# A change to a kernel

A Trainium2 kernel in raw Bass. Each change is traced through the code before it is run; then its result is given, and at the end why.

## The inputs

From the reference program:

~~~python
D_MODEL = 1024
BATCH = 1
SEQ = 256
DEPTH = 2
N_HEADS_A = 8
HEAD_DIM_A = 64
KV_LATENT = 256
IDX_HEADS = 8
IDX_DIM = 64
TOPK_MAX = 256
Q_BLOCK = 128
SSM_D_INNER = 1024
SSM_HEADS = 16
SSM_HEAD_DIM = SSM_D_INNER // SSM_HEADS
SSM_GROUPS = 2
SSM_STATE = 128
SSM_CONV = 4
SSM_CHUNK = 128
SC_WIDTH = D_MODEL
SC_CONV = 3
D_FF = -(-8 * D_MODEL // (3 * 256)) * 256
EPS = 1e-6
A_SIZES = (N_HEADS_A * HEAD_DIM_A, KV_LATENT, IDX_HEADS * IDX_DIM, IDX_DIM, IDX_HEADS)
B_SIZES = (SSM_D_INNER, SSM_D_INNER + 2 * SSM_GROUPS * SSM_STATE, SSM_HEADS)
D_IN_EVEN = sum(A_SIZES) + sum(B_SIZES)
D_OUT_EVEN = N_HEADS_A * HEAD_DIM_A + SSM_D_INNER
DEPTH_2 = 1
NORM_EPS = 1e-6
HG_HEADS = 4
HG_KDIM = 128
HG_VDIM = 128
HG_CHUNK = 64
HG_WIDTH = HG_HEADS * HG_KDIM
ATT_GROUPS = ((128, 1), (512, 4), (2048, 16))
ATT_N_GROUPS = 3
ATT_HEADS_PER_GROUP = 4
ATT_HEAD_DIM = 64
ATT_BLOCK = 128
ATT_WIDTH = ATT_N_GROUPS * ATT_HEADS_PER_GROUP * ATT_HEAD_DIM
PEER_HEADS = 8
def setup_inputs(seed=0):
    out = dict(first_inputs(seed))
    for name, value in second_inputs(seed + 1).items():
        if name != "x":
            out[name + "_2"] = value
    return out
def setup_inputs(seed=0):
    import zlib
    import numpy as np
    out = dict(_drawn_inputs(seed))
    spreads = {}
    factors = {'l0_kv_norm': 4.246,
     'l1_ffn_norm': 2.712,
     'norm1_g_2': 2.761,
     'hg_norm_g_2': 13.186,
     'hg_lb_logits_2': 43.493,
     'q_norm_g_2': 6.319,
     'k_norm_g_2': 25.147,
     'norm2_g_2': 24.288}
    for name, (base, spread) in spreads.items():
        noise = np.random.default_rng([zlib.crc32(name.encode()), seed]).standard_normal(out[name].shape)
        drawn = base * np.exp(spread * noise) if base else spread * noise
        out[name] = __import__('jax').numpy.asarray(drawn.astype(out[name].dtype))
    for name, factor in factors.items():
        out[name] = (out[name] * factor).astype(out[name].dtype)
    return out
~~~

## The kernel

This version passes the check below. Parts that the changes do not touch are left out, as marked.

~~~python
from contextlib import ExitStack
import concourse.bass as bass
import numpy as np
from concourse import mybir
ALU = mybir.AluOpType
ACT = mybir.ActivationFunctionType
AX = mybir.AxisListType
F32 = mybir.dt.float32
F32R = mybir.dt.float32r
U32 = mybir.dt.uint32
P = 128
S = 256
NT = S // P
D = 1024
KC = D // P
FF = 2816
FC = FF // P
EPS = 1e-6
UNIT = 1024
SLOTS = 4
HALF = UNIT // 2
HSLOTS = 4
AHEAD = 2
H_A, DH_A, KV = 8, 64, 256
TOPK = 64
SSM_H, SSM_G, SSM_R, SSM_P = 16, 2, 8, 64
NSMALL = H_A + SSM_H
HEAD_GROUPS = 6
HG_H, HG_C = 4, 64
GROUPS = 3
DILATION = (1, 4, 16)
DH_B = 64
PEER_H, PEER_K, NKEYS = 8, 16, 128
GATED = 56
EARLY = NKEYS - GATED
BUILD_ITERS = 2
BUILD_UNITS = GATED // BUILD_ITERS
PICKED = 32
T = S - PICKED
LANES = P // PICKED
FETCH = 3
GROUPS_OF_4 = T // 4
BUILD_GROUPS = GROUPS_OF_4 // BUILD_ITERS
assert BUILD_UNITS == BUILD_GROUPS
PICK_GROUPS = [7 + 5 * s // 2 for s in range(20)]
PICK_UNITS = [2 + (13 * s) // 5 for s in range(PICKED - 20)] + [37 + (8 * s) // 3 for s in range(PICKED)]
FETCH_UNITS = {PICK_GROUPS[s - FETCH] + 3: s for s in range(FETCH, 20 + FETCH) if PICK_GROUPS[s - FETCH] + 3 < GATED}
STAGED = 3
SPILL_LAG = 5
BACK = 8
BIG = 1e30
MARK = -3e38
VEC = {}
_n = 0
for _name, _w in (("attn_norm", 8), ("ffn0_norm", 8), ("conv_norm", 8), ("ffn1_norm", 8),
                  ("norm1", 8), ("norm2", 8), ("ssm_norm", 8), ("xbc_w", 48), ("xbc_b", 12),
                  ("sc_w", 24), ("hg_norm", 1), ("lb", 8), ("q_norm", 1), ("k_norm", 1), ("final_norm", 8)):
    VEC[_name] = (_n, _n + _w)
    _n += _w
NVEC = _n
ROW = {}
_n = 0
for _name, _w in (("kv_norm", KV), ("A_log", SSM_H), ("dt_bias", SSM_H), ("D", SSM_H)):
    ROW[_name] = (_n, _n + _w)
    _n += _w
NROW = _n
LATE_SCALE = (0, 1, 2, 3, 5, 6)
SUMS_BEFORE = {1: 0, 2: 1, 3: 2, 5: 3, 6: 5}
SCALED_SUMS = (1, 2, 3)
NTH = {0: 0, 1: 1, 2: 2, 3: 3, 6: 4}
class Phase:
    def __init__(self, name, iters, units, first):
        assert iters == 1 or units % SLOTS == 0
        self.name, self.iters, self.units, self.first = name, iters, units, first
def pipeline_phases(name, n, m, up):
    iters = (n - 1) // m
    left = n - iters * m
    return [(f"{name}_head", 1, up), (f"{name}_loop", iters, m * (up + 1)),
            (f"{name}_tail", 1, (left - 1) * (up + 1) + 1)]
def stream_phases():
    out = [("l0_index", 1, 8),
           ("l0_feature", 1, 16),
           ("l0_z", 1, KC),
           ("l0_out", 1, 12)]
    out += pipeline_phases("ffn0", FC, 4, 2)
    out += pipeline_phases("sc", KC, 2, 3)
    out += pipeline_phases("ffn1", FC, 4, 2)
    out += [("l2_token", 1, KC + 2),
            ("l2_mix", 1, 24),
# ... lines 90 to 96 stand in the diff
        phases[name] = Phase(name, iters, units, first)
        first += iters * units
    return phases, first
PHASES, NUNITS = stream_phases()
def loop_turns(n, m, q):
    return len(range(q, n, m))
X_BANKS = (6, 7, 2, 3, 6, 7, 2, 3, 6, 7, 6, 7)
def bank_turns():
    out = []
    def norm(n):
        out.extend((f"hT{n}_{j}", (4, 6, 5, 7)[j], 1) for j in range(4))
    def attention(name, n, logit_banks, at, pt, o):
        for i in range(n + 2):
            if i < n:
                for b in range(logit_banks[i]):
                    out.append((f"{name}_s{i}_{b}", at[i % len(at)] + b, 1))
            if 1 <= i <= n:
                for b in range(logit_banks[i - 1]):
                    out.append((f"{name}_pT{i - 1}_{b}", pt + b, 1))
            if i >= 2:
                out.append((f"{name}_o{i - 2}", o[i % len(o)], 1))
    norm(0)
    out += [("rb0", 7, 1), ("idx0", 0, 1), ("idx1", 1, 1), ("idx2", 2, 1), ("ckv0", 3, 1), ("ckv1", 4, 1)]
    out += [("small", 5, 1), ("q0", 6, 1), ("q1", 7, 1)]
    out += [("il0", 0, 1), ("il1", 1, 1), ("il2", 2, 1), ("il3", 5, 1)]
    out += [("cT", 3, 1), ("KT0", 4, 1), ("KT1", 3, 1), ("il4", 0, 1), ("il5", 1, 1), ("V0", 4, 1), ("V1", 3, 1)]
    for i in range(HEAD_GROUPS):
        out += [(f"dsa_s{i}", 0, 1), (f"dsa_pT{i}", 4, 1)]
    out += [("dsa_o0", 5, 1), ("dsa_o1", 5, 1)]
    out += [(f"xu{u}", X_BANKS[u], 1) for u in range(12)]
    out += [("acs", 1, 1), ("BT", 1, 1), ("cb", 0, 1), ("ab0", 3, 1), ("xsT0", 1, 1), ("xsT2", 2, 1)]
    out += [("ab1", 0, 1), ("ab4", 4, 1), ("ab5", 5, 1)]
    out += [("z_0", 2, 1), ("z_2", 3, 1), ("z_1", 6, 1), ("z_3", 7, 1)]
    out += [("xsT1", 1, 1), ("xsT3", 0, 1), ("ab2", 4, 1), ("ab3", 5, 1), ("st0", 1, 1), ("st1", 0, 1)]
    out += [("yd0", 1, 1), ("oT0", 0, 1), ("ab6", 4, 1), ("ab7", 5, 1), ("yd2", 0, 1), ("yo0", 1, 1)]
    out += [("yd1", 1, 1), ("oT1", 0, 1), ("yd3", 0, 1), ("yo1", 1, 1)]
    out += [("acc0_0", 4, 1), ("acc0_2", 5, 1), ("acc0_1", 2, 1), ("acc0_3", 3, 1)]
    out += [("yT0", 0, 1), ("yT1", 1, 1), ("yT2", 6, 1), ("yT3", 7, 1)]
    for n, name, chunks in ((1, "ffn0", FC), (2, "sc", KC), (3, "ffn1", FC)):
        norm(n)
        out += [(f"rb{n}", 7, 1)]
        out += [(f"acc{n}_{k}", k, 1) for k in range(4)]
        m = 2 if name == "sc" else 4
        if name != "sc":
            for b in range(2):
                out += [(f"{name}_gate{b}", 4 + 2 * b, chunks // 2), (f"{name}_up{b}", 5 + 2 * b, chunks // 2)]
        else:
            out += [(f"{name}_up{q}", 4 + q, loop_turns(chunks, m, q)) for q in range(m)]
            out += [(f"{name}_gate{q}", 6 + q, loop_turns(chunks, 2, q)) for q in range(2)]
    norm(5)
    out += [("rb5", 7, 1)]
    out += [(f"tok_{k}", k, 1) for k in range(4)] + [("tok4", 4, 1), ("tok5", 5, 1)]
    out += [(f"mix{p}", 4 + p, 3) for p in range(4)] + [(f"gates{p}", 4 + p, 4) for p in range(2)]
    out += [("same0", 2, 1), ("same1", 3, 1), ("nssk0", 0, 1), ("nssk1", 1, 1), ("nssk2", 2, 1)]
    out += [("A0", 3, 1), ("A1", 0, 1), ("ksT0", 1, 1), ("ksT1", 2, 1), ("kv0", 3, 1), ("kv1", 0, 1), ("kv2", 1, 1)]
    out += [("ssqq", 2, 1), ("ho0", 7, 1), ("ho1", 7, 1), ("hss0", 7, 1), ("hss1", 7, 1)]
    attention("dil", NT * 4, [1, 2] * 4, (0,), 2, (6,))
    out += [("ybT", 4, 1)]
    for j in range(4):
        out += [(f"bra{j}", j % 2, 1), (f"brb{j}", 2 + j % 2, 1)]
    out += [(f"acc5_{k}", 4 + k, 1) for k in range(4)]
    norm(6)
    out += [("rb6", 2, 1)]
    out += [("pq0", 0, 2), ("pq1", 1, 2)]
    out += [(f"ps{j}", j % 4, 1) for j in range(8)]
    out += [(f"early{q}", 4 + q, EARLY // 4) for q in range(4)]
    out += [("sel0", 0, 1), ("sel1", 1, 1), ("iota", 1, 1)]
    out += [(f"G{q}", (0, 2, 3, 7)[q], GROUPS_OF_4 // 4) for q in range(4)]
    out += [(f"build{q}", 4 + q, loop_turns(GATED, 3, q)) for q in range(3)]
    out += [(f"acc6_{k}", (4, 5, 0, 2, 3, 1, 7, 6)[k], 1) for k in range(8)]
    out += [(f"picked_rows{k}", (4, 0, 5, 2)[k], 1) for k in range(4)]
    return out
ANNOUNCED_ELSEWHERE = ("idx", "ckv", "q0", "q1", "xu", "z_", "acc", "ffn0_", "sc_", "ffn1_", "tok", "mix",
                       "gates", "pq", "early", "build", "iota")
def count_turns():
    used, full, at = [0] * 8, [0] * 8, {}
    for name, bank, iters in bank_turns():
        at[name] = (bank, used[bank], full[bank])
# ... lines 175 to 179 left out
def build(nc, stream, x, vec, row, row2, kv_w, br_w, key_w, u_rows, v_rows, gain_row, spill, out):
# ... lines 181 to 185 left out
    with ctx:
# ... lines 187 to 225 left out
        class Plan:
            def __init__(self, at=0):
                self.at = at
            def take(self, size, split=None, **k):
                v = arena[:, self.at:self.at + size]
                self.at += size
                assert self.at <= ARENA, self.at
# ... lines 233 to 258 left out
        assert a.at <= ARENA - D
# ... lines 260 to 280 left out
        assert b.at <= ARENA - UNIT
# ... lines 282 to 300 left out
        assert c.at <= GATED * T
        G = arena[:, 0:NKEYS * T].rearrange("p (i t) -> p i t", t=T)
        copies = arena[:, NKEYS * T:NKEYS * T + D]
        fetched = arena[:, NKEYS * T + D:NKEYS * T + (1 + FETCH) * D].rearrange("p (b f) -> p b f", b=FETCH)
        assert NKEYS * T + (1 + FETCH) * D <= ARENA
        expert_sum = copies
# ... lines 307 to 310 left out
        pick_rms = rows[:, 4 * PICKED:4 * PICKED + 1]
# ... lines 312 to 336 left out
        def ev(name):
            if name not in events:
                events[name] = sem(name)
            return events[name]
        def number(phase, e, i=0, k=1, more=0):
# ... lines 342 to 346 left out
        def turn_of(phase, e, i=0, more=0):
# ... lines 348 to 350 left out
        def unit_in(phase, e, i=0):
# ... lines 352 to 356 left out
        def unit_used(phase, e, i=0):
# ... lines 358 to 381 left out
        class Chain:
# ... lines 383 to 390 left out
            def leave(self, iters):
                assert self.n - self.start == self.per, (self.n - self.start, self.per)
# ... lines 393 to 422 left out
            return v.rearrange("p (n f) -> p n f", f=head_group(i)[2])
        DIL_WIDTHS = [GROUPS * P * (i % NT + 1) for i in range(NT * 4)]
        block = ctx.enter_context(nc.Block())
        @block.sync
        def _(sp):
            for t in range(NT):
                sp.dma_start(X[:, t, :], x[t * P:(t + 1) * P, :]).then_inc(ev("x_loaded"), 16)
            spill_late = []
            def copy_last_tokens():
                sp.wait_ge(ev("h_scaled"), 4)
                sp.dma_start(fetched[:, 0, :], gain_row.partition_broadcast(P)).then_inc(ev("copies_in"), 16)
                for g in range(LANES):
                    lanes = slice(g * PICKED, (g + 1) * PICKED)
                    sp.dma_start(copies[lanes, :], X[last_tokens, 1, :]).then_inc(ev("copies_in"), 16)
                    sp.dma_start(pick_rms[lanes, :], stat[last_tokens, 7:8]).then_inc(ev("copies_in"), 16)
            def spread_picks():
                sp.wait_ge(ev("pick_index"), 1)
                for g in range(LANES):
                    lanes = slice(g * PICKED, (g + 1) * PICKED)
                    sp.dma_start(pick_index[lanes, :], index_u[last_tokens, lanes]).then_inc(ev("pick_index_in"), 16)
                    sp.dma_start(pick_gate[lanes, :], SEL[last_tokens, 1, 2, lanes]).then_inc(ev("pick_gate_in"), 16)
            def spill_one(n):
                sp.wait_ge(*read_out(f"build{n % 3}", n // 3))
                sp.dma_start(spill[n], stage[:, n % STAGED, :]) \
                    .then_inc(ev(f"spilled{n % STAGED}"), 16)
            def back_one(n):
                sp.dma_start(back[:, n % BACK, :], spill[n]).then_inc(ev(f"back{n % BACK}_in"), 16)
            for p in PHASES.values():
                if p.iters == 1:
                    for e in range(p.units):
                        if p.first + e >= SLOTS:
                            sp.wait_ge(split[slot(p.name, e)], turn_of(p.name, e))
                        sp.dma_start(ring[:, slot(p.name, e), :], stream[p.first + e]) \
                            .then_inc(loaded[slot(p.name, e)], 16)
                    if p.name == "l0_index":
                        sp.dma_start(kvw, kv_w).then_inc(ev("kv_w_loaded"), 16)
                elif p.name == "peer_build":
                    for n in range(GATED):
                        i, e = n // BUILD_UNITS, n % BUILD_UNITS
                        sp.wait_ge(split[slot(p.name, e)], turn_of(p.name, e, i))
                        sp.dma_start(ring[:, slot(p.name, e), :], stream[p.first + n]) \
                            .then_inc(loaded[slot(p.name, e)], 16)
                        if n >= SPILL_LAG:
                            spill_one(n - SPILL_LAG)
                    for n in range(GATED - SPILL_LAG, GATED):
                        spill_late.append(n)
                elif p.name == "peer_rest":
                    for n in range(GATED):
                        i, e = n // 4, n % 4
                        sp.wait_ge(split[slot(p.name, e)], turn_of(p.name, e, i))
                        sp.dma_start(ring[:, slot(p.name, e), :], stream[p.first + n]) \
                            .then_inc(loaded[slot(p.name, e)], 16)
                        if n > SLOTS and n - SLOTS + BACK - 1 < GATED:
                            sp.wait_ge(ev("reweighed"), n - SLOTS)
                            back_one(n - SLOTS + BACK - 1)
                elif p.name == "peer_late":
                    for n in range(EARLY):
                        i, e = n // 4, n % 4
                        sp.wait_ge(split[slot(p.name, e)], turn_of(p.name, e, i))
                        sp.dma_start(ring[:, slot(p.name, e), :], stream[p.first + n]) \
                            .then_inc(loaded[slot(p.name, e)], 16)
                        if spill_late:
                            spill_one(spill_late.pop(0))
                        if n == EARLY - BACK - 2:
                            for b in range(STAGED):
                                sp.wait_ge(ev(f"spilled{b}"), 16 * loop_turns(GATED, STAGED, b))
                            sp.wait_ge(*full("G3", GROUPS_OF_4 // 4 - 1))
                        if EARLY - BACK - 2 <= n < EARLY - 2:
                            back_one(n - (EARLY - BACK - 2))
                else:
                    with sp.Fori(0, p.iters) as i:
                        for e in range(p.units):
                            sp.wait_ge(split[slot(p.name, e)], turn_of(p.name, e, i))
# ... lines 496 to 505 stand in the diff
                sp.dma_start(out[t * P:(t + 1) * P, h * HALF:(h + 1) * HALF],
                             X[:, t, h * HALF:(h + 1) * HALF]).then_inc(stored, 16)
            sp.wait_ge(stored, 16 * 4)
        @block.gpsimd
        def _(pool):
            chain = Chain(pool, pool_chain)
            chain(nc.gpsimd.memset(ones[:], 1.0))
            nc.gpsimd.affine_select(ident[:], ones[:], [[-1, P]], ALU.is_equal, 0.0, 0, 1) \
                .then_inc(ev("ident_made"), 1)
            pool.dma_start(rows[:], row.partition_broadcast(P)).then_inc(ev("rows_loaded"), 16)
            chain(nc.gpsimd.tensor_scalar(zblk[:], ones[:], 0.0, None, ALU.mult))
            chain(nc.gpsimd.memset(epst[:], EPS))
            chain(nc.gpsimd.memset(eps64[:], DH_B * EPS))
            chain(nc.gpsimd.affine_select(tri, ones[:], [[1, P]], ALU.is_ge, 0.0, 0, -1))
            chain(nc.gpsimd.memset(block64, 0.0))
            chain(nc.gpsimd.memset(block64[0:64, 0:64], 1.0))
            chain(nc.gpsimd.memset(block64[64:128, 64:128], 1.0))
            chain(nc.gpsimd.memset(lower, 0.0))
            chain(nc.gpsimd.memset(lowerm, 0.0))
            chain(nc.gpsimd.affine_select(lower, lower, [[-1, 2 * P]], ALU.is_ge, -BIG, P, 1))
            chain(nc.gpsimd.affine_select(lowerm, lowerm, [[-1, 2 * P]], ALU.is_ge, -BIG, P, 1))
            chain(nc.gpsimd.tensor_scalar(lowerm, lowerm, -BIG, None, ALU.add))
            chain(nc.gpsimd.affine_select(band, lower, [[1, 2 * P]], ALU.is_ge, -BIG, 0, -1))
            nc.gpsimd.iota(iota128[:], [[1, P]], 0, 0,
                           allow_small_or_imprecise_dtypes=True).then_inc(ev("consts_made"), 1)
            def split_unit(phase, e, i=0):
                for k in range(2):
                    hs = half_slot(phase, e, k)
                    pool.wait_ge(*half_rounded(phase, e, i, k))
                    nc.gpsimd.tensor_tensor(w_lo[:, hs, :], ring[:, slot(phase, e), k * HALF:(k + 1) * HALF],
                                            w_hi[:, hs, :].bitcast(F32), ALU.subtract) \
                        .then_inc(split[slot(phase, e)] if k else first_split, 1)
            def fetch(s):
                if s == 0:
                    pool.wait_ge(ev("copies_made"), 1)
                    pool.wait_ge(ev("pick_index_in"), 16 * LANES)
                if s >= FETCH:
                    pool.wait_ge(ev("pick_used"), s - FETCH + 1)
                k = s % PICKED
                nc.gpsimd.indirect_dma_start(fetched[:, s % FETCH, :], None, (u_rows if s < PICKED else v_rows),
                                             bass.IndirectOffsetOnAxis(pick_index[:, k:k + 1], 0)) \
                    .then_inc(ev(f"fetched{s % FETCH}"), 16)
            def make_selector():
                pool.wait_ge(ev("copies_made"), 1)
                chain(nc.gpsimd.memset(selector[:], 0.0))
                into = selector[:, P - PICKED:P]
                for g in range(LANES):
                    chain(nc.gpsimd.tensor_tensor(into, into, ident[:, g * PICKED:(g + 1) * PICKED], ALU.add))
                pool.sem_inc(ev("selector_made"), 1)
            for p in PHASES.values():
                if p.name in ("peer_late", "peer_rest"):
                    continue
                if p.name == "peer_build":
                    begun = 0
                    for n in range(GATED):
                        split_unit(p.name, n % BUILD_UNITS, n // BUILD_UNITS)
                        if n == 1:
                            for s in range(FETCH):
                                fetch(s)
                            begun = FETCH
                        if n in FETCH_UNITS:
                            assert FETCH_UNITS[n] == begun
                            fetch(begun)
                            begun += 1
                    make_selector()
                    for s in range(begun, 2 * PICKED):
                        fetch(s)
                elif p.iters == 1:
                    for e in range(p.units):
                        split_unit(p.name, e)
                        if p.name == "l2_gates" and e == 12:
                            pool.wait_ge(ev("ya_ready"), 1)
                            pool.dma_start(branch_w, br_w).then_inc(ev("branch_loaded"), 16)
# ... lines 579 to 588 left out
        def _(pe):
# ... lines 590 to 1118 left out
            def experts():
# ... lines 1120 to 1140 left out
                for phase, at in (("peer_early0", 0), ("peer_early1", PHASES["peer_early0"].iters)):
# ... lines 1142 to 1159 left out
                for i in range(BUILD_ITERS):
                    for g in range(BUILD_GROUPS):
                        scatter(g, i)
                        c = i * BUILD_UNITS + g
                        pe.wait_ge(*before_turn(f"build{c % 3}", c // 3))
                        feature_apart(bank(f"build{c % 3}"), "peer_build", g, i, n=T)
                def late_unit(n):
                    phase, at = ("peer_late", n) if n < EARLY else ("peer_rest", n - EARLY)
# ... lines 1168 to 1216 left out
        def _(act):
# ... lines 1218 to 1584 left out
            def experts():
# ... lines 1586 to 1608 left out
                before_last = 4 * PHASES["peer_early0"].iters
                for u in range(EARLY):
                    phase, at = ("peer_early0", u) if u < before_last else ("peer_early1", u - before_last)
# ... lines 1612 to 1627 left out
                activated(EARLY - 1)
# ... lines 1629 to 1632 left out
                act.wait_ge(ev("pick_index_in"), 16 * LANES)
                act.wait_ge(ev("pick_gate_in"), 16 * LANES)
                for n in range(GROUPS_OF_4):
# ... lines 1636 to 1640 left out
                    follow("peer_build", g, i)
# ... lines 1642 to 1647 left out
                    act.wait_ge(*unit_used("peer_build", g, i))
# ... lines 1649 to 1652 left out
                def late_half(n, half):
                    if n < NKEYS:
                        phase, at = ("peer_late", n) if n < EARLY else ("peer_rest", n - EARLY)
                        round_unit(phase, at % 4, at // 4, (half,))
                def late_step(n):
                    phase, at = ("peer_late", n) if n < EARLY else ("peer_rest", n - EARLY)
                    nxt = n + 1
                    act.wait_ge(*(unit_used(phase, at % 4 - 1, at // 4) if at else
                                  unit_used("peer_build", BUILD_UNITS - 1, BUILD_ITERS - 1) if n == 0 else
                                  unit_used("peer_late", 3, EARLY // 4 - 1)))
                    if nxt >= EARLY:
                        act.wait_ge(ev("reweighed"), nxt - EARLY + 1)
                    A(A_hi[:, nxt % 2, 0:T], chunk(GATED + nxt if nxt < EARLY else nxt - EARLY),
# ... lines 1666 to 1699 left out
        def _(dve):
# ... lines 1701 to 2158 left out
                    for h in range(HG_H):
                        cols = slice(h * P, (h + 1) * P)
                        ins = V.scalar_tensor_tensor(ST[:, n, cols], ST[:, n - 1, cols],
                                                     lbt[:, 32 + 4 * h + n:33 + 4 * h + n], bank(f"kv{n}")[:, cols],
                                                     ALU.mult, ALU.add)
                    ins.then_inc(*frees(f"kv{n}"))
                dve.wait_ge(*full("ssqq"))
                for t in range(NT):
                    ins = V.tensor_scalar(qn[:, 12 * t:12 * t + 12], bank("ssqq")[:, 12 * t:12 * t + 12],
                                          stat[:, 4 + t:5 + t], None, ALU.mult)
                ins.then_inc(*frees("ssqq"))
                for p in (10, 11):
                    mix_scaled(p)
                dve.wait_ge(ev("q_rms"), 1)
                chain(V.reciprocal(qn[:], qn[:]))
                for t in range(NT):
                    chain(V.tensor_scalar(qn[:, 12 * t:12 * t + 12], qn[:, 12 * t:12 * t + 12],
                                          stat[:, 6 + t:7 + t], None, ALU.mult))
                def parts(i):
                    t, h = i % 2, i // 2
                    w, at = (t + 1) * P, t * GROUPS * P
                    out = [[], []]
                    for g in range(GROUPS):
                        col = t * 12 + 4 * g + h
                        out[g * w // 512].append(((g * w) % 512, g * w, w, qn[:, col:col + 1],
                                                  masks[:, at + g * w:at + (g + 1) * w]))
                    return [segments for segments in out if segments]
                mg = MG.rearrange("p (c t) -> p c t", t=S)
                b2 = lambda n: bank(n)[:].rearrange("p (c t) -> p c t", t=S)
                def recurrent_gated(j):
                    dve.wait_ge(ev("gate_sig"), j + 1)
                    dve.wait_ge(*full(f"bra{j}"))
                    V.tensor_tensor(mg[:, 2 * j:2 * j + 2, :], b2(f"bra{j}"), F2[:, 24 + 2 * j:26 + 2 * j, :],
                                    ALU.mult).then_inc(*frees(f"bra{j}"))
                for i in range(NT * 4 + 2):
                    if i < 8:
                        scaled("l2_gates", i, f"gates{i % 2}", i // 2, 24 + 2 * i).then_inc(*frees(f"gates{i % 2}"))
                    attention_step("dil", i, LG1, DIL_WIDTHS, parts,
                                   lambda i: YB[:, i % 2, (i // 2) * 64:(i // 2 + 1) * 64])
                    if i < 2:
                        dve.wait_ge(*full(f"hss{i}"))
                        V.tensor_scalar(HT[:, i * 512:(i + 1) * 512], bank(f"hss{i}")[:], 1.0 / 128, EPS,
                                        ALU.mult, ALU.add).then_inc(*frees(f"hss{i}"))
                        dve.wait_ge(*read_out(f"hss{i}"))
                        dve.sem_inc(ev("hss_ms"), 1)
                    if i == 1:
                        dve.wait_ge(ev("mix_silu"), 2)
                        chain(V.scalar_tensor_tensor(h4(HG), h4(HG), vcol("hg_norm"), F2[:, 20:24, :], ALU.mult,
                                                     ALU.mult))
                    if i in (2, 3):
                        half = slice((i - 2) * 512, (i - 1) * 512)
                        dve.wait_ge(ev("hss_rms"), 1)
                        chain(V.reciprocal(HT[:, half], HT[:, half]))
                    if i == 4:
                        V.tensor_tensor(YA, HG, HT, ALU.mult).then_inc(ev("ya_ready"), 1)
                    if i == NT * 4:
                        recurrent_gated(0)
                recurrent_gated(1)
                for j in range(4):
                    c2 = slice(2 * j, 2 * j + 2)
                    dve.wait_ge(*full(f"brb{j}"))
                    V.tensor_tensor(F2[:, 32 + 2 * j:34 + 2 * j, :], b2(f"brb{j}"), F2[:, 32 + 2 * j:34 + 2 * j, :],
                                    ALU.mult).then_inc(*frees(f"brb{j}"))
                    dve.wait_ge(*read_out(f"bra{j}"))
                    dve.wait_ge(*read_out(f"brb{j}"))
                    chain(V.tensor_tensor(mg[:, c2, :], mg[:, c2, :], F2[:, 32 + 2 * j:34 + 2 * j, :], ALU.add))
                    chain(V.tensor_copy(h_hi[:, c2, :], mg[:, c2, :]))
                    V.tensor_tensor(h_lo[:, c2, :], mg[:, c2, :], h_hi[:, c2, :].bitcast(F32),
                                    ALU.subtract).then_inc(ev("merged"), 1)
                    if j < 2:
                        recurrent_gated(j + 2)
                add_to_residual(5, "l2_out", 7)
            def experts():
                chain(V.tensor_copy(iota16, iota128[:, 0:16]))
# ... lines 2233 to 2239 stand in the diff
                        V.tensor_tensor(hidden, hidden, chunk(GATED + u), ALU.add).then_inc(ev("early_sum"), 1)
                        emitted.append(u)
                for t in range(NT):
                    for h in range(PEER_H):
                        for k in range(2):
                            dve.wait_ge(*read_out(f"ps{4 * t + 2 * (h // 4) + k}"))
                            s, v = PS[:, t, h, k, :], T16[:, t, h, k, :]
                            at = ((t * PEER_H + h) * 2 + k) * 16
                            idx = I16[:, at:at + 16].bitcast(U32)
                            chain(V.max(v[:, 0:8], s))
                            chain(V.max_index(idx[:, 0:8], v[:, 0:8], s))
                            chain(V.match_replace(PW, v[:, 0:8], s, MARK))
                            chain(V.max(v[:, 8:16], PW))
                            chain(V.max_index(idx[:, 8:16], v[:, 8:16], PW))
                            summed_early(1)
                        chain(V.tensor_tensor(CAND.rearrange("p (i j) -> p i j", i=16),
                                              T16[:, t, h, 0, :].unsqueeze(2).broadcast_to([P, 16, 16]),
                                              T16[:, t, h, 1, :].unsqueeze(1).broadcast_to([P, 16, 16]), ALU.add))
                        v, idx = TS[:, t, h, :], PU[:, t, h * 16:(h + 1) * 16].bitcast(U32)
                        chain(V.max(v[:, 0:8], CAND))
                        chain(V.max_index(idx[:, 0:8], v[:, 0:8], CAND))
                        summed_early(1)
                        chain(V.match_replace(CW, v[:, 0:8], CAND, MARK))
                        chain(V.max(v[:, 8:16], CW))
                        chain(V.max_index(idx[:, 8:16], v[:, 8:16], CW))
                    chain(V.tensor_copy(SEL[:, t, 2, 0:PEER_H], TS[:, t, :, 0]))
                    V.tensor_tensor(TS[:, t, :, :], TS[:, t, :, :],
                                    SEL[:, t, 2, 0:PEER_H].unsqueeze(2).broadcast_to([P, PEER_H, 16]),
                                    ALU.subtract).then_inc(ev("top_diff"), 1)
                    half = slice(t * 256, (t + 1) * 256)
                    chain(V.tensor_copy(IF[:, t, :, :, :].rearrange("p h k c -> p (h k c)"),
                                        I16[:, half].bitcast(U32)))
                    chain(V.tensor_scalar(PU2[:, 0, :].bitcast(U32), PU[:, t, :].bitcast(U32), 4, None,
# ... lines 2273 to 2283 stand in the diff
                            chosen = psum[n % 3][:].rearrange("p (f a) -> p f a", a=16)
                            chain(V.tensor_tensor(chosen, places[:, k, 32 * n:32 * n + 32].unsqueeze(2)
                                                  .broadcast_to([P, 32, 16]),
                                                  iota16.unsqueeze(1).broadcast_to([P, 32, 16]), ALU.is_equal))
                            c4 = chosen.rearrange("p (h c) a -> p h c a", h=2)
                            chain(V.tensor_tensor(c4, c4, IF[:, t, two, k, :].unsqueeze(2)
                                                  .broadcast_to([P, 2, 16, 16]), ALU.mult))
                            chain(V.tensor_reduce(SEL[:, t, k, 32 * n:32 * n + 32], chosen, AX.X, ALU.add))
                            summed_early(1)
                for t in range(NT):
                    dve.wait_ge(ev("top_exp"), t + 1)
                    chain(V.tensor_reduce(PF[:, 0, 0:PEER_H], TS[:, t, :, :], AX.X, ALU.add))
                    chain(V.reciprocal(PF[:, 1, 0:PEER_H], PF[:, 0, 0:PEER_H]))
                    V.tensor_tensor(SEL[:, t, 2, :].rearrange("p (h c) -> p h c", h=PEER_H), TS[:, t, :, :],
                                    PF[:, 1, 0:PEER_H].unsqueeze(2).broadcast_to([P, PEER_H, 16]),
                                    ALU.mult).then_inc(ev("chosen"), 1)
# ... lines 2300 to 2313 stand in the diff
                    if s == 0:
                        dve.wait_ge(ev("copies_made"), 1)
                    if s == PICKED:
                        dve.wait_ge(ev("pick_gelu"), 1)
                        dve.wait_ge(ev("pick_gate_in"), 16 * LANES)
                        chain(V.tensor_tensor(pick_weight, pick_act, pick_gate, ALU.mult))
                    dve.wait_ge(ev(f"fetched{s % FETCH}"), 16 * (s // FETCH + 1))
                    if s < PICKED:
                        ins = V.scalar_tensor_tensor(b, b, 1.0, copies, ALU.mult, ALU.mult,
                                                     accum_out=pick_act[:, k:k + 1])
                    elif s == PICKED:
                        dve.wait_ge(ev("pick_used"), PICKED)
                        ins = V.tensor_scalar(expert_sum, b, pick_weight[:, 0:1], None, ALU.mult)
                    else:
                        dve.wait_ge(ev("pick_used"), s)
                        ins = V.scalar_tensor_tensor(expert_sum, b, pick_weight[:, k:k + 1], expert_sum, ALU.mult,
                                                     ALU.add)
                    ins.then_inc(ev("pick_used"), 1)
                def one_hots(n):
                    if n >= 2:
                        dve.wait_ge(*full(f"G{(n - 2) % 4}", (n - 2) // 4))
                    for k in range(4):
                        tok = 4 * n + k
                        V.tensor_scalar(OH1[:, n % 2, k, :], iota, selT[:, 0, tok:tok + 1],
                                        selT[:, 2, tok:tok + 1], ALU.is_equal, ALU.mult)
                    second = selT[:, 1, 4 * n:4 * n + 4]
                    V.tensor_tensor(OH2[:, n % 2, :, :], iota.unsqueeze(1).broadcast_to([P, 4, P]),
                                    second.unsqueeze(2).broadcast_to([P, 4, P]),
                                    ALU.is_equal).then_inc(ev("one_hot"), 1)
                def weigh(n):
                    name = f"G{n % 4}"
                    dve.wait_ge(*full(name, n // 4))
                    dve.wait_ge(ev("gates_copied"), n + 1)
                    a4 = G[:, GATED:NKEYS, 4 * n:4 * n + 4]
                    V.tensor_tensor(a4, a4, bank(name)[:].rearrange("p (t k) -> p k t", t=4)[:, GATED:NKEYS, :],
                                    ALU.mult).then_inc(*frees(name))
                def summed_build(n):
                    i, g = n // BUILD_GROUPS, n % BUILD_GROUPS
                    dve.wait_ge(*unit_used("peer_build", g, i))
                    dve.wait_ge(ev("build_low"), n + 1)
# ... lines 2354 to 2361 stand in the diff
                    summed_build(n - 2)
                    if n in PICK_GROUPS:
                        pick(PICK_GROUPS.index(n))
                V.memset(mx8[:], 0.0).then_inc(*frees("iota"))
                weigh(GROUPS_OF_4 - 2)
                summed_build(GROUPS_OF_4 - 2)
                weigh(GROUPS_OF_4 - 1)
                for q in range(4):
                    dve.wait_ge(*read_out(f"G{q}", GROUPS_OF_4 // 4 - 1))
                def split_unit(phase, e, i=0, halves=range(2)):
                    for k in halves:
                        hs = half_slot(phase, e, k)
                        dve.wait_ge(*half_rounded(phase, e, i, k))
                        V.tensor_tensor(w_lo[:, hs, :], ring[:, slot(phase, e), k * HALF:(k + 1) * HALF],
                                        w_hi[:, hs, :].bitcast(F32), ALU.subtract) \
                            .then_inc(split[slot(phase, e)] if k else first_split, 1)
                def low(n):
                    dve.wait_ge(ev("late_high"), n + 1)
                    V.tensor_tensor(A_lo[:, n % 2, 0:T], chunk(GATED + n if n < EARLY else n - EARLY),
                                    A_hi[:, n % 2, 0:T].bitcast(F32), ALU.subtract).then_inc(ev("late_act"), 1)
                def reweigh(c):
                    b = back[:, c % BACK, :]
                    dve.wait_ge(ev(f"back{c % BACK}_in"), 16 * (c // BACK + 1))
                    V.tensor_tensor(G[:, c, :], G[:, c, :], b, ALU.mult).then_inc(ev("reweighed"), 1)
                last = PHASES["peer_build"].iters - 1
                for k in range(2):
                    dve.wait_ge(*half_split("peer_build", BUILD_UNITS - 1, last, k))
                split_unit("peer_late", 0)
                low(0)
                summed_build(GROUPS_OF_4 - 1)
                split_unit("peer_late", 1)
                def split_late(n, half):
                    if n < NKEYS:
                        phase, at = ("peer_late", n) if n < EARLY else ("peer_rest", n - EARLY)
                        split_unit(phase, at % 4, at // 4, (half,))
                for n in range(NKEYS):
                    if n + 1 < NKEYS:
                        low(n + 1)
                    if n:
                        split_late(n + 1, 1)
                    if n in (EARLY - 4, EARLY - 3):
                        reweigh(n + 4 - EARLY)
                    if n >= EARLY and n - EARLY + 2 < GATED:
                        reweigh(n - EARLY + 2)
                    if n in PICK_UNITS:
                        pick(20 + PICK_UNITS.index(n))
                    split_late(n + 2, 0)
                for k in range(KC):
                    dve.wait_ge(ev("features_summed"), k + 1)
                    b = bank(f"acc6_{k}")
                    V.tensor_copy(by_feature[:, k, :], b[:, 0:T]).then_inc(ev("features_copied"), 1)
                    dve.wait_ge(ev("features_copied"), k + 1)
                    V.tensor_tensor(by_feature[:, k, :], by_feature[:, k, :], b[:, T:2 * T],
                                    ALU.add).then_inc(*frees(f"acc6_{k}"))
                    dve.wait_ge(*read_out(f"acc6_{k}"))
                    dve.sem_inc(ev("by_feature"), 1)
                for k in (0, 2, 1, 3):
                    t, cols = k // 2, slice(k % 2 * HALF, (k % 2 + 1) * HALF)
                    dve.wait_ge(*full(f"picked_rows{k}"))
                    V.tensor_tensor(X[:, t, cols], X[:, t, cols], bank(f"picked_rows{k}")[:],
                                    ALU.add).then_inc(*frees(f"picked_rows{k}"))
            dve.wait_ge(ev("vecs_loaded"), 16)
            final = vecs[:, VEC["final_norm"][0]:VEC["final_norm"][1]]
            chain(V.tensor_tensor(final, final, vecs[:, VEC["norm1"][0]:VEC["norm1"][1]], ALU.mult))
            norm_late(0, "attn_norm", 1)
            mixer0()
            norm_late(1, "ffn0_norm", 2)
            ffn(1, "ffn0")
            norm_late(2, "conv_norm", 3)
            short_conv()
            norm_late(3, "ffn1_norm", 4)
            ffn(3, "ffn1")
            norm_final(5)
            mixer2()
# ... lines 2436 to 2455 left out
def _layout(a):
# ... lines 2457 to 2484 left out
    assert len(stream) == NUNITS, (len(stream), NUNITS)
# ... lines 2486 to 2510 left out
~~~

## The check

Each version is built for the chip and then run in the instruction-level simulator with its race detector on. The run must end, and the outputs must be finite and agree with the reference within bounds. A version can fail by a data race, a semaphore race, a deadlock, NaN or inf, wrong values, a read of memory that it has not written, or a refusal by the build. The simulator fills memory that was never written with NaN and refuses most reads of bytes that still belong to an earlier tile.

## Change 1, to the kernel above

~~~diff
--- before.py
+++ after.py
@@ -90,7 +90,7 @@
             ("l2_gates", 1, 16),
             ("l2_out", 1, 8),
             ("peer_q", 2, 4)]
-    out += [("peer_early0", EARLY // 4 - 2, 4), ("peer_early1", 2, 4), ("peer_build", BUILD_ITERS, BUILD_UNITS),
+    out += [("peer_early0", EARLY // 4 - 1, 4), ("peer_early1", 1, 4), ("peer_build", BUILD_ITERS, BUILD_UNITS),
             ("peer_late", EARLY // 4, 4), ("peer_rest", GATED // 4, 4)]
     phases, first = {}, 0
     for name, iters, units in out:
@@ -496,10 +496,10 @@
                             sp.dma_start(ring[:, slot(p.name, e), :],
                                          stream[bass.ds(i * p.units + (p.first + e), 1), :, :]
                                          .rearrange("u p f -> p (u f)")).then_inc(loaded[slot(p.name, e)], 16)
-                    if p.name == "peer_early0":
-                        copy_last_tokens()
-                    if p.name == "peer_early1":
-                        spread_picks()
+                if p.name == "peer_early0":
+                    copy_last_tokens()
+                if p.name == "peer_early1":
+                    spread_picks()
             for k in (0, 2, 1, 3):
                 t, h = k // 2, k % 2
                 sp.wait_ge(*read_out(f"picked_rows{k}"))
@@ -2233,7 +2233,7 @@
                 emitted = []
                 def summed_early(n):
                     for u in range(len(emitted), min(len(emitted) + n, EARLY)):
-                        phase, at = ("peer_early0", 0) if u < EARLY - 8 else ("peer_early1", EARLY - 8)
+                        phase, at = ("peer_early0", 0) if u < EARLY - 4 else ("peer_early1", EARLY - 4)
                         dve.wait_ge(*unit_used(phase, u % 4, (u - at) // 4))
                         dve.wait_ge(ev("early_low"), u + 1)
                         hidden = bank(f"early{u % 4}")[:, 0:T]
@@ -2273,11 +2273,13 @@
                                           ALU.logical_shift_right))
                     chain(V.tensor_scalar(PU2[:, 1, :].bitcast(U32), PU[:, t, :].bitcast(U32), 15, None,
                                           ALU.bitwise_and))
+                    summed_early(1)
                     for n in range(4, 8):
                         dve.wait_ge(*read_out(f"ps{n}"))
                     places = psum[3][:, 0:256].rearrange("p (k f) -> p k f", k=2)
                     chain(V.tensor_copy(places.rearrange("p k f -> p (k f)"),
                                         PU2.rearrange("p k f -> p (k f)").bitcast(U32)))
+                    summed_early(1)
                     for k in range(2):
                         for n in range(4):
                             two = slice(2 * n, 2 * n + 2)
@@ -2300,14 +2302,11 @@
                     dve.wait_ge(ev("chosen"), t + 1)
                 chain(V.scalar_tensor_tensor(index_f, SEL[:, 1, 0, :], float(NKEYS), SEL[:, 1, 1, :], ALU.mult, ALU.add))
                 V.tensor_copy(index_u, index_f).then_inc(ev("pick_index"), 1)
-                summed_early(EARLY - 8 - len(emitted))
+                assert len(emitted) == EARLY - 4
                 for t in range(NT):
                     dve.wait_ge(*read_out(f"sel{t}"))
                 iota = bank("iota")[:, 0:P]
                 chain(V.tensor_copy(iota, iota128[:]))
-                dve.wait_ge(ev("copies_in"), 16 * (1 + 2 * LANES))
-                V.scalar_tensor_tensor(copies, copies, pick_rms, fetched[:, 0, :], ALU.mult,
-                                       ALU.mult).then_inc(ev("copies_made"), 1)
                 def pick(s):
                     b = fetched[:, s % FETCH, :]
                     k = s % PICKED
@@ -2354,8 +2353,13 @@
                     hidden = bank(f"build{n % 3}")[:, 0:T]
                     V.tensor_tensor(hidden, hidden, stage[:, n % STAGED, :], ALU.add).then_inc(ev("build_sum"), 1)
                 one_hots(0)
+                summed_early(1)
                 one_hots(1)
-                summed_early(8)
+                summed_early(1)
+                dve.wait_ge(ev("copies_in"), 16 * (1 + 2 * LANES))
+                V.scalar_tensor_tensor(copies, copies, pick_rms, fetched[:, 0, :], ALU.mult,
+                                       ALU.mult).then_inc(ev("copies_made"), 1)
+                summed_early(2)
                 for n in range(2, GROUPS_OF_4):
                     one_hots(n)
                     weigh(n - 2)
~~~

### Trace

1. Hunks in order.
- Phases: `peer_early0` goes from 16 to 17 trips of 4 units, and `peer_early1` from 2 trips to 1. With EARLY = 72 the border moves from unit 64 to unit 68.
- Sync queue: `copy_last_tokens()` and `spread_picks()` move out of the `else` arm to phase level.
- `summed_early`: the border becomes `EARLY - 4`.
- Two more `summed_early(1)` per `t`, around the wait on `ps4..7` (banks 0..3 read out).
- After `pick_index`: the leftover sum call becomes an assert, and the `copies` product leaves this place.
- After `one_hots(0)` and `one_hots(1)`: sums 1 + 1, the `copies_in` wait with the product that raises `copies_made`, then sums 2.

2. Does the sync queue still issue every unit? `peer_early1` now has `p.iters == 1`, so it takes the first arm. For e = 0..3, first + e is far above SLOTS, so `sp.wait_ge(split[slot(p.name, e)], turn_of(p.name, e))` runs, followed by the load with `loaded += 16`. The helper calls would never run from inside the `else` arm for this phase. They now follow the whole if/elif chain, so `spread_picks` is issued once, after unit 71, as before. `copy_last_tokens` comes after unit 67 instead of 63. The Phase assert accepts iters == 1, and 17 trips of 4 units keep slot alignment.

3. Do the other queues accept the new shape? GpSimd has `elif p.iters == 1: for e in range(p.units): split_unit(p.name, e)`, and its extra DMA is tied to `l2_gates`. Four splits result, one per unit. TensorE takes its offset from `PHASES["peer_early0"].iters`, now 17, so bank turns of `early{q}` are 0..16 and then 17. That is 18 turns, and `bank_turns` declares `EARLY // 4` = 18. ScalarE uses `before_last = 4 * iters` = 68. Unit 67 maps to early0, position 67, trip 16; unit 68 maps to early1, position 0. The loop bodies of TensorE and ScalarE are left out.

4. `summed_early` indices: u = 0 gives early0 e 0 trip 0; u = 35 gives e 3 trip 8; u = 67 gives e 3 trip 16, the last trip. u = 68 gives early1 e 0, (68 - 68)//4 = 0, and u = 71 gives e 3 trip 0. Nothing asks for trip 1 of early1 or trip 17 of early0.

5. Is the assert true? Per `t`, 8 heads give 8·(2 + 1) = 24, the two new calls give 2, and the k,n loops give 2·4 = 8. The total is 34, or 68 for both t, which equals `EARLY - 4`. The old code made 64 and its leftover call was zero. Afterwards 1 + 1 + 2 = 4 brings the total to 72. `emitted` never needs its `min` cap, and ScalarE's `activated(EARLY - 1)` gets its last sum.

6. Are the added sums safe beside their neighbours? The first follows the bitwise_and into PU2, and the second follows the copy from PU2 into `places` (psum[3]). Each sum writes `bank(f"early{u % 4}")[:, 0:T]`, banks 4..7, and reads `chunk(GATED + u)`. `places` and `chosen` occupy psum 0..3, so bytes and banks are disjoint. The top-k operations are wrapped in `chain`, whose body is left out. The new sum neither reads nor writes PU2, `places` or IF, so it needs no result of theirs. The Trainium skill's VectorE page warns that same-engine read-after-write needs a semaphore; here no such pair is created. The bank access waits on `unit_used` and `early_low`, as in every other sum. The operands are one PSUM and one SBUF input with an fp32 output, within the PSUM page's limit of one PSUM tensor input.

7. Could the earlier sums close a cycle with ScalarE's exponent? VectorE raises `top_diff` to 1 after 24 sums, as before, but to 2 after 34 + 24 = 58 sums instead of 56. Should ScalarE wait for `top_diff` 2 before producing `early_low` 57 or 58, the queues would lock. The position of that wait is in left-out lines. VectorE asks for `top_exp` only after both t are selected, at sum 68. If that work hangs on `before_last`, it moves from 64 to 68 and leaves room. No printed line places it at 56 or 57, so no failure follows.

8. Does the selector transfer deadlock? VectorE waits for `read_out(f"sel{t}")` after 68 sums, formerly 64. If TensorE makes the selection after early0, it has issued units 0..67; unit 67 reuses early3 after unit 63, whose sum is done. ScalarE can need at most sum 68 for units before the border, and all 68 are emitted before the wait. The number of sums matches the moved border, which is what the assert pins. The exact placement of the transposes is left out.

9. The moved `copies` product. It waits for `copies_in` = 16·(1 + 2·4) = 144: one gain DMA, four row DMAs and four rms DMAs, each +16, issued in `copy_last_tokens`. Those are queued after unit 67's load, which needs the split of unit 63; nothing there needs VectorE's last sums. The full total means that every transfer has landed, since all increments are required.

10. Who uses `copies_made`? `fetch(0)` waits for it before overwriting `fetched[:, 0, :]`, so the gain row is not destroyed while the product reads it. `pick(0)` occurs at n = 7, after the new place, and waits too. `make_selector` also waits. `one_hots(0)` and `one_hots(1)` do not touch `copies` by their printed operands; they read `iota`, written by a chained copy, and `selT`, after the `sel` read-outs.

11. Does GpSimd waiting later on `copies_made` lock anything? At build n = 1 it stalls after splitting early 68..71 and build 0 and 1. VectorE needs sums for u = 68 and 69 before the product. Their splits come earlier in GpSimd order, and their banks early0 and early1 depend on sums 65 and 66, already done. `pick_index_in` comes from `spread_picks`, whose `pick_index` is raised before all this. The chain therefore advances.

12. The last sums, u = 70 and 71, come after the product. TensorE's first builds want banks 4..6 freed by early units 68..70, and G3 wants bank 7 after unit 71. VectorE issues both sums before entering `for n in range(2, ...)`, where `one_hots(2)` waits for G0 turn 0 in bank 0. G0 does not depend on the product. The first `summed_build` follows after all 72 sums, in order.

13. Weighing. Counts, turns, offsets and the re-indented calls agree, and all 72 sums are emitted. The riskiest new access is the product reading `fetched[:, 0, :]` later than before, closed by `pool.wait_ge(ev("copies_made"), 1)` in `fetch(0)`. The residual risk is a lock from the unseen ScalarE and TensorE placement around `before_last`. The forecast is that the version passes.

Verdict before the run: it passes the check (chance of passing: 83 in 100).

### Result

The version passed the check. It also gave the right result on a Trainium2 chip.

## Why change 1 passed

A near version deadlocked:

~~~text
DeadlockException: Deadlock detected!
simulate(): machine quiescent with 38 timeline(s) still parked — deadlock:
  core 0 I-13685: parked on SemWait { wait: SyncWait { sync_type: semaphore, id: 156, ant_name: Some("pick_index_in"), wait_mode: sem_ge_imm, wait_value: Some(64), wait_reg: None }, receive_overhead_ns: 4 }
  core 0 I-17844: parked on SemWait { wait: SyncWait { sync_type: semaphore, id: 234, ant_name: Some("gates_copied"), wait_mode: sem_ge_imm, wait_value: Some(1), wait_reg: None }, receive_overhead_ns: 7 }
[cut]
~~~

From that version to this one:

~~~diff
--- before.py
+++ after.py
@@ -497,8 +497,8 @@
                                          stream[bass.ds(i * p.units + (p.first + e), 1), :, :]
                                          .rearrange("u p f -> p (u f)")).then_inc(loaded[slot(p.name, e)], 16)
-                    if p.name == "peer_early0":
-                        copy_last_tokens()
-                    if p.name == "peer_early1":
-                        spread_picks()
+                if p.name == "peer_early0":
+                    copy_last_tokens()
+                if p.name == "peer_early1":
+                    spread_picks()
             for k in (0, 2, 1, 3):
                 t, h = k // 2, k % 2
~~~

The riskiest place is the sync queue. With `("peer_early1", 1, 4)` the phase has `p.iters == 1`, so it takes the first arm and never enters the final `else`.

The near version kept both helper calls in that `else`. `copy_last_tokens()` still ran there, because `peer_early0` has 17 trips, but `spread_picks()` was never issued. Nothing then raised `pick_index_in` or `pick_gate_in`.

The message shows a wait for `pick_index_in` at 64, which is `16 * LANES` with LANES = 4. I-13685 is likely ScalarE's `act.wait_ge(ev("pick_index_in"), 16 * LANES)`, though Pool's `fetch(0)` has the same wait. ScalarE would stand there before its group loop, whose left-out lines likely raise `gates_copied`; the message shows the wait for 1 on it unmet. I-17844 is likely VectorE's `dve.wait_ge(ev("gates_copied"), n + 1)` in `weigh(0)`.

Moving `if p.name == "peer_early1":` to phase level issues the four pairs of DMAs whichever arm ran. The deciding rule comes from the code: an action keyed to a phase must be reachable in the arm that phase takes.

The border also agrees: the selection work emits 2 * 34 = 68 sums, `assert len(emitted) == EARLY - 4` pins it, and 1 + 1 + 2 bring it to 72.

The trace in hindsight. The forecast was right. Step 2 decided it: it saw that `peer_early1` takes the first arm and that the calls "would never run from inside the `else` arm for this phase". The near version's message confirms that. The recount gives 34 sums per `t`, 58 before the second `top_diff`, and 144 for `copies_in`, as steps 5, 7 and 9 say. Steps 3, 7, 8 and 12 leaned on left-out ScalarE or TensorE lines, and steps 3, 7 and 8 said so. The pass settles their doubt about a lock for this version in the simulator, and the correct chip run shows that it also completes there.

To carry over. When a phase's trip count drops to one, check which arm of each engine's phase dispatch it now takes, and that every helper tied to its name, with the semaphores it raises, is still issued.
